# A change to a kernel

A Trainium2 kernel in Tile. Each change is traced through the code before it is run; then its result is given, and at the end why.

## The reference

~~~python
import jax, jax.numpy as jnp
from jax import lax
import numpy as np
D_MODEL = 1024
BATCH = 1
SEQ = 512
DEPTH = 1
POOL_WIDTH = D_MODEL // 2
POOL_GROUPS = 4
POOL_GROUP_WIDTH = POOL_WIDTH // POOL_GROUPS
POOL_WINDOWS = (2, 4, 8, 16)
CONV_WIDTH = D_MODEL // 2
CONV_KERNEL = 31
N_BRANCHES = 2
IN_WIDTH = POOL_WIDTH + 2 * CONV_WIDTH + N_BRANCHES * D_MODEL
PEER_HEADS = 8
PEER_KEY_DIM = 256
PEER_HALF_DIM = PEER_KEY_DIM // 2
N_KEYS = 128
N_EXPERTS = N_KEYS * N_KEYS
PEER_TOPK_HALF = 16
PEER_TOPK = 16
PEER_CHUNK = 128
N_MOD = 6
EPS = 1e-6
kernel_name = "hybrid_pool_conformer_peer_adaln"
def rmsnorm(x, g):
    xf = x.astype(jnp.float32)
    y = xf * lax.rsqrt(jnp.mean(xf * xf, axis=-1, keepdims=True) + EPS)
    return (y * g.astype(jnp.float32)).astype(x.dtype)
def layernorm(x, g, b):
    xf = x.astype(jnp.float32)
    mu = jnp.mean(xf, axis=-1, keepdims=True)
    var = jnp.mean(jnp.square(xf - mu), axis=-1, keepdims=True)
    y = (xf - mu) * lax.rsqrt(var + EPS)
    return (y * g.astype(jnp.float32) + b.astype(jnp.float32)).astype(x.dtype)
def causal_window_mean(xg, w):
    s = xg.shape[1]
    xf = xg.astype(jnp.float32)
    cs = jnp.cumsum(xf, axis=1)
    shifted = jnp.pad(cs, ((0, 0), (w, 0), (0, 0)))[:, :s]
    count = jnp.minimum(jnp.arange(1, s + 1), w).astype(jnp.float32)[None, :, None]
    return ((cs - shifted) / count).astype(xg.dtype)
def pool_branch(p, pool_w, pool_scale, pool_up):
    b, s, _ = p.shape
    pooled = jnp.concatenate(
        [causal_window_mean(p[..., i * POOL_GROUP_WIDTH:(i + 1) * POOL_GROUP_WIDTH], w)
         for i, w in enumerate(POOL_WINDOWS)], axis=-1)
    mixed = (pooled - p).reshape(b, s, POOL_GROUPS, POOL_GROUP_WIDTH)
    mixed = jnp.einsum('bsgc,gcd->bsgd', mixed, pool_w).reshape(b, s, POOL_WIDTH)
    return (mixed * pool_scale) @ pool_up
def conformer_branch(a, dw_kernel, dw_bias, ln_g, ln_b, conv_out):
    glu = a[..., :CONV_WIDTH] * jax.nn.sigmoid(a[..., CONV_WIDTH:])
    y = lax.conv_general_dilated(
        glu, dw_kernel[:, None, :].astype(glu.dtype), window_strides=(1,),
        padding=[(CONV_KERNEL - 1, 0)], dimension_numbers=('NWC', 'WIO', 'NWC'),
        feature_group_count=CONV_WIDTH) + dw_bias
    y = layernorm(y, ln_g, ln_b)
    y = y * jax.nn.sigmoid(y)
    return y @ conv_out
def peer(h, w_query, keys_1, keys_2, expert_u, expert_v):
    b, s, d = h.shape
    flat = h.reshape(b * s // PEER_CHUNK, PEER_CHUNK, d)
    def chunk_fn(hc):
        q = (hc @ w_query).reshape(PEER_CHUNK, PEER_HEADS, PEER_KEY_DIM)
        s1 = jnp.einsum('chk,nk->chn', q[..., :PEER_HALF_DIM], keys_1)
        s2 = jnp.einsum('chk,nk->chn', q[..., PEER_HALF_DIM:], keys_2)
        v1, i1 = lax.top_k(s1, PEER_TOPK_HALF)
        v2, i2 = lax.top_k(s2, PEER_TOPK_HALF)
        cand = (v1[..., :, None] + v2[..., None, :]).reshape(PEER_CHUNK, PEER_HEADS, -1)
        cand_idx = (i1[..., :, None] * N_KEYS + i2[..., None, :]).reshape(PEER_CHUNK, PEER_HEADS, -1)
        top_s, pos = lax.top_k(cand, PEER_TOPK)
        experts = jnp.take_along_axis(cand_idx, pos, axis=-1)
        gate = jax.nn.softmax(top_s.astype(jnp.float32), axis=-1).astype(hc.dtype)
        u = jnp.take(expert_u, experts, axis=0)
        act = jax.nn.gelu(jnp.einsum('chkd,cd->chk', u, hc))
        v = jnp.take(expert_v, experts, axis=0)
        return jnp.einsum('chk,chkd->cd', gate * act, v)
    return lax.map(chunk_fn, flat).reshape(b, s, d)
def setup_inputs(seed: int = 0) -> dict:
    key = jax.random.key(seed)
    ks = jax.random.split(key, 24)
    def nrm(k, shape, scale):
        return jax.random.normal(k, shape, jnp.float32) * scale
    def gain(k, shape):
        return 1.0 + 0.05 * jax.random.normal(k, shape, jnp.float32)
    L = DEPTH
    return {
        "x": nrm(ks[0], (BATCH, SEQ, D_MODEL), 1.0),
        "c": nrm(ks[1], (BATCH, D_MODEL), 1.0),
        "ada_w": nrm(ks[2], (L, D_MODEL, N_MOD * D_MODEL), 0.5 * D_MODEL ** -0.5),
        "ada_b": nrm(ks[3], (L, N_MOD * D_MODEL), 0.01),
        "norm1_g": gain(ks[4], (L, D_MODEL)),
        "w_in": nrm(ks[5], (L, D_MODEL, IN_WIDTH), D_MODEL ** -0.5),
        "b_in": nrm(ks[6], (L, IN_WIDTH), 0.01),
        "pool_w": nrm(ks[7], (L, POOL_GROUPS, POOL_GROUP_WIDTH, POOL_GROUP_WIDTH), POOL_GROUP_WIDTH ** -0.5),
        "pool_scale": gain(ks[8], (L, POOL_WIDTH)),
        "pool_up": nrm(ks[9], (L, POOL_WIDTH, D_MODEL), POOL_WIDTH ** -0.5),
        "dw_kernel": nrm(ks[10], (L, CONV_KERNEL, CONV_WIDTH), CONV_KERNEL ** -0.5),
        "dw_bias": nrm(ks[11], (L, CONV_WIDTH), 0.01),
        "conv_ln_g": gain(ks[12], (L, CONV_WIDTH)),
        "conv_ln_b": nrm(ks[13], (L, CONV_WIDTH), 0.01),
        "conv_out": nrm(ks[14], (L, CONV_WIDTH, D_MODEL), CONV_WIDTH ** -0.5),
        "w_out": nrm(ks[15], (L, D_MODEL, D_MODEL), D_MODEL ** -0.5),
        "norm2_g": gain(ks[16], (L, D_MODEL)),
        "w_query": nrm(ks[17], (L, D_MODEL, PEER_HEADS * PEER_KEY_DIM), D_MODEL ** -0.5),
        "sub_keys_1": nrm(ks[18], (L, N_KEYS, PEER_HALF_DIM), PEER_HALF_DIM ** -0.5),
        "sub_keys_2": nrm(ks[19], (L, N_KEYS, PEER_HALF_DIM), PEER_HALF_DIM ** -0.5),
        "expert_u": nrm(ks[20], (L, N_EXPERTS, D_MODEL), D_MODEL ** -0.5),
        "expert_v": nrm(ks[21], (L, N_EXPERTS, D_MODEL), PEER_HEADS ** -0.5),
        "final_g": gain(ks[22], (D_MODEL,)),
    }
def reference(x, c, ada_w, ada_b, norm1_g, w_in, b_in, pool_w, pool_scale, pool_up,
              dw_kernel, dw_bias, conv_ln_g, conv_ln_b, conv_out, w_out, norm2_g,
              w_query, sub_keys_1, sub_keys_2, expert_u, expert_v, final_g):
    c_act = jax.nn.silu(c)
    for l in range(DEPTH):
        mod = c_act @ ada_w[l] + ada_b[l]
        shift1, scale1, gate1, shift2, scale2, gate2 = [
            m[:, None, :] for m in jnp.split(mod, N_MOD, axis=-1)]
        h = rmsnorm(x, norm1_g[l]) * (1.0 + scale1) + shift1
        proj = h @ w_in[l] + b_in[l]
        p = proj[..., :POOL_WIDTH]
        a = proj[..., POOL_WIDTH:POOL_WIDTH + 2 * CONV_WIDTH]
        g = proj[..., POOL_WIDTH + 2 * CONV_WIDTH:]
        y_pool = pool_branch(p, pool_w[l], pool_scale[l], pool_up[l])
        y_conv = conformer_branch(a, dw_kernel[l], dw_bias[l], conv_ln_g[l], conv_ln_b[l], conv_out[l])
        merged = jax.nn.sigmoid(g[..., :D_MODEL]) * y_pool + jax.nn.sigmoid(g[..., D_MODEL:]) * y_conv
        x = x + gate1 * (merged @ w_out[l])
        h2 = rmsnorm(x, norm2_g[l]) * (1.0 + scale2) + shift2
        x = x + gate2 * peer(h2, w_query[l], sub_keys_1[l], sub_keys_2[l], expert_u[l], expert_v[l])
    return rmsnorm(x, final_g)
_drawn_inputs = setup_inputs
def setup_inputs(seed=0):
    import zlib
    import numpy as np
    out = dict(_drawn_inputs(seed))
    spreads = {}
    factors = {'ada_b': 5.793,
     'norm1_g': 4.995,
     'b_in': 32.221,
     'pool_scale': 6.507,
     'dw_bias': 53.14,
     'conv_ln_g': 48.409,
     'conv_ln_b': 64.0,
     'norm2_g': 22.096}
    for name, (base, spread) in spreads.items():
        noise = np.random.default_rng([zlib.crc32(name.encode()), seed]).standard_normal(out[name].shape)
        drawn = base * np.exp(spread * noise) if base else spread * noise
        out[name] = __import__('jax').numpy.asarray(drawn.astype(out[name].dtype))
    for name, factor in factors.items():
        out[name] = (out[name] * factor).astype(out[name].dtype)
    return out
~~~

## The kernel

This version passes the check below. Parts that the changes do not touch are left out, as marked.

~~~python
from contextlib import ExitStack
import concourse.bass as bass
import concourse.tile as tile
from concourse import mybir
from concourse.masks import make_identity
F32 = mybir.dt.float32
F16 = mybir.dt.float16
I32 = mybir.dt.int32
U32 = mybir.dt.uint32
AF = mybir.ActivationFunctionType
OP = mybir.AluOpType
AX = mybir.AxisListType
PSUM = bass.MemoryType.PSUM
P = 128
T = 512
D = 1024
NDC = D // P
NH = 8
TOPK = 16
HK = NH * TOPK
NB = 128
NA = T - NB
NTILE = 128
KCONV = 31
EPS = 1e-6
WS = 256.0
IWS = 1.0 / WS
VS = 64.0
GS = 4096.0
TG = 8
TST = 16
NS = 49
LAG, SPEND, DB, HOLD, VX = 3, 1.1, 3, 4, 1
LASTN = 3
TV = 4
SW = 0.9
WSP = 0.5
BU, BV = 2.75, 0.9
STAIR = [TOPK // (a + 1) for a in range(TOPK)]
NCAND = sum(STAIR)
STARTS = [sum(STAIR[:a]) for a in range(TOPK)]
COLS = {}
_n = 0
for _name, _w in (("c", 8), ("ada_b", 48), ("norm1_g", 8), ("norm2_g", 8), ("b_in", 28),
                  ("pool_scale", 4), ("dw_bias", 4), ("conv_ln_g", 4), ("conv_ln_b", 4),
                  ("dw_kernel", 4 * KCONV)):
    COLS[_name] = (_n, _w)
    _n += _w
NCOLS = _n
def body(tc, xt, cols, c_row, ada_t, win, pool_w, pup, cvo, wout, wq, keys, ut, un, vn, fg, out, dbg=None):
    nc = tc.nc
    V, A, G, PE, SP = nc.vector, nc.scalar, nc.gpsimd, nc.tensor, nc.sync
    es = ExitStack()
    const = es.enter_context(tc.tile_pool(name="const", bufs=1))
    stream = es.enter_context(tc.tile_pool(name="stream", bufs=1))
    dram = es.enter_context(tc.tile_pool(name="dram", bufs=1, space=bass.MemoryType.DRAM))
    ps_s = es.enter_context(tc.tile_pool(name="ps_s", bufs=2, space=PSUM))
    es.enter_context(tc.manual_schedule())
    def dump(name, ap):
        if dbg is not None and name in dbg:
            SP.dma_start(dbg[name], ap)
    def bc_row(ap, n):
        return bass.AP(tensor=ap.tensor, offset=ap.offset, ap=[[0, P], [1, n]])
    colt = const.tile([P, NCOLS], F32, name="colt")
    SP.dma_start(colt, cols)
    def col(name):
        o, w = COLS[name]
        return colt[:, o:o + w]
    ident = const.tile([P, P], F32, name="ident")
    make_identity(nc, ident)
    identh = const.tile([P, P], F16, name="identh")
    V.tensor_copy(identh, ident)
    ones_d = const.tile([P, P], F32, name="ones_d")
    V.memset(ones_d, 1.0 / D)
    ones_c = const.tile([P, P], F32, name="ones_c")
    V.memset(ones_c, 1.0 / 512)
    eps = const.tile([P, 1], F32, name="eps")
    V.memset(eps, EPS)
    keyt = const.tile([P, 2, P], F32, name="keyt")
    h2hi = const.tile([P, NDC, T], F16, name="h2hi")
    h2lo = const.tile([P, NDC, T], F16, name="h2lo")
    h2b = const.tile([P, D], F32, name="h2b")
    gate2 = const.tile([P, D], F32, name="gate2")
    x1d = dram.tile([T // P, P, D], F32, name="x1d")
    wd = dram.tile([NA // TST, P, P, TST], F32, name="wd")
    def load_unit(src, bufs=4, pool=None):
        f = (pool or stream).tile([P, 1024], F32, name="unit_f", tag="f32", bufs=bufs)
        SP.dma_start(f, src)
        return f
    def split_unit(f, scale, bufs=4, pool=None):
        pool = pool or stream
        hi = pool.tile([P, 1024], F16, name="unit_hi", tag="hi", bufs=bufs)
        lo = pool.tile([P, 1024], F16, name="unit_lo", tag="lo", bufs=bufs)
        A.activation(hi, f, AF.Copy, scale=scale)
        V.scalar_tensor_tensor(lo, f, scale, hi, op0=OP.mult, op1=OP.subtract)
        return hi, lo
# ... lines 97 to 99 left out
    loaded, halves, used = {}, {}, [0]
    def run_ahead(n, nl=4, ns=3):
        for j in range(n, min(n + nl, len(units))):
            if j not in loaded:
                loaded[j] = load_unit(units[j])
        for j in range(n, min(n + ns, len(units))):
            if j not in halves:
                halves[j] = split_unit(loaded[j], WS)
    def next_unit():
        n = used[0]
        used[0] += 1
        run_ahead(n)
        return halves.pop(n)
    fill = []
    def spend(us, width=1):
        k = 0
        while us > 0 and fill:
            g = fill[k % min(width, len(fill))]
            try:
                us -= next(g)
                k += 1
            except StopIteration:
                fill.remove(g)
        return us
    def mm3(o, a, b, start, stop):
        PE.matmul(o, a[0], b[0], start=start, stop=False)
        PE.matmul(o, a[0], b[1], start=False, stop=False)
        PE.matmul(o, a[1], b[0], start=False, stop=stop)
    xs_ = ExitStack()
    xp = xs_.enter_context(tc.tile_pool(name="xp", bufs=1, side="right"))
    x_t = xp.tile([P, NDC, T], F32, name="x_t")
    fs = ExitStack()
    front = fs.enter_context(tc.tile_pool(name="front", bufs=1))
    psf = fs.enter_context(tc.tile_pool(name="psf", bufs=1, space=PSUM))
    def ps():
        return psf.tile([P, 512], F32, name="mm", tag="mm", bufs=4)
    def dense(rhs, p=None):
        hi, lo = next_unit()
        p = ps()
        for k in range(NDC):
            s = slice(k * P, (k + 1) * P)
            mm3(p, (hi[:, s], lo[:, s]), (rhs[0][:, k], rhs[1][:, k]), k == 0, k == NDC - 1)
        return p
    crow = front.tile([P, D], F32, name="crow")
    SP.dma_start(crow, bc_row(c_row, D))
    for k in range(NDC):
        SP.dma_start(x_t[:, k], xt[:, k])
    A.activation(crow, crow, AF.Silu)
    mods = [const.tile([P, NDC], F32, name=f"mod{b}") for b in range(6)]
    sig = front.tile([P, 16, T], F32, name="sig")
    pn1 = psf.tile([P, 512], F32, name="ssq", tag="st", bufs=2)
    for k in range(NDC):
        sq = front.tile([P, 512], F32, name="sq", tag="sql", bufs=4)
        A.activation(sq, x_t[:, k], AF.Square)
        PE.matmul(pn1, ones_d, sq, start=(k == 0), stop=(k == NDC - 1))
    rstd = front.tile([P, 512], F32, name="rstd")
    A.activation(rstd, pn1, AF.Sqrt, bias=eps)
    shift1, a1 = mods[0], mods[1]
    for u in range(2 * NDC):
        f = load_unit(ada_t[u])
        b, j = divmod(u, NDC)
        V.scalar_tensor_tensor(f, f, 1.0, crow, op0=OP.mult, op1=OP.mult, accum_out=mods[b][:, j:j + 1])
        if u == 7:
            V.tensor_tensor(shift1, shift1, col("ada_b")[:, 0:8], op=OP.add)
            V.reciprocal(rstd, rstd)
        if u >= 8:
            V.tensor_tensor(sig[:, u - 8], x_t[:, u - 8], rstd, op=OP.mult)
    V.tensor_tensor(a1, a1, col("ada_b")[:, 8:16], op=OP.add)
    V.scalar_tensor_tensor(a1, a1, 1.0, col("norm1_g"), op0=OP.add, op1=OP.mult)
    run_ahead(0, ns=0)
    def modulate(acol, scol, hi, lo, n):
        for k in range(NDC + 1):
            if k < NDC:
                A.activation(hi[:, k], sig[:, k], AF.Identity, scale=acol[:, k:k + 1], bias=scol[:, k:k + 1])
                V.tensor_scalar(sig[:, k], sig[:, k], acol[:, k:k + 1], scol[:, k:k + 1], op0=OP.mult, op1=OP.add)
            if k:
                V.tensor_tensor(lo[:, k - 1], sig[:, k - 1], hi[:, k - 1], op=OP.subtract)
            if k in (1, 4):
                run_ahead(n, nl=1 + k // 4, ns=1 + k // 4)
    hhi = front.tile([P, NDC, T], F16, name="hhi")
    hlo = front.tile([P, NDC, T], F16, name="hlo")
    modulate(a1, shift1, hhi, hlo, 0)
    dump("hhi", hhi)
    bin_ = col("b_in")
    yc = front.tile([P, 4, T], F32, name="yc")
    dwk = front.tile([P, 4 * KCONV], F32, name="dwk")
    V.tensor_scalar(dwk, col("dw_kernel"), IWS, None, op0=OP.mult)
    bws = front.tile([P, 4], F32, name="bws")
    V.tensor_scalar(bws, bin_[:, 4:8], WS, None, op0=OP.mult)
    PADC = KCONV - 1
    pw = front.tile([P, 4, P], F32, name="pw")
    SP.dma_start(pw, pool_w)
    SP.dma_start(keyt, keys)
    rec = front.tile([P, 4, 16], F32, name="rec")
    for q in range(4):
        for i in range(16):
            G.memset(rec[:, q, i:i + 1], 1.0 / min(i + 1, 2 << q))
    mxhi = front.tile([P, 4, T], F16, name="mxhi")
    mxlo = front.tile([P, 4, T], F16, name="mxlo")
    ychi = front.tile([P, 4, T], F16, name="ychi")
    yclo = front.tile([P, 4, T], F16, name="yclo")
    def conv(q, g):
        y = yc[:, q]
        V.tensor_scalar(y, g[:, 0:T], dwk[:, q * KCONV:q * KCONV + 1], col("dw_bias")[:, q:q + 1],
                        op0=OP.mult, op1=OP.add)
        yield 0.6
        for i in range(1, KCONV):
            V.scalar_tensor_tensor(y, g[:, i:i + T], dwk[:, q * KCONV + i:q * KCONV + i + 1], y,
                                   op0=OP.mult, op1=OP.add)
            yield 0.68
    def windows(q, p):
        pt = front.tile([P, 16 + T], F32, name="pt", bufs=2)
        G.memset(pt[:, :16], 0.0)
        A.activation(pt[:, 16:], p, AF.Identity, scale=IWS, bias=bin_[:, q:q + 1])
        cur, step = pt, 1
        while step < (2 << q):
            nx = front.tile([P, 16 + T], F32, name="win%d" % step, tag="pwa" if step in (1, 4) else "pwb", bufs=1)
            if 4 * step <= (2 << q):
                G.memset(nx[:, :16], 0.0)
            G.tensor_tensor(nx[:, 16:], cur[:, 16:], cur[:, 16 - step:16 - step + T], op=OP.add)
            cur, step = nx, 2 * step
        return cur, pt
    def pooled(q, cur, pt):
        df = front.tile([P, T], F32, name="df", tag="df", bufs=2)
        V.scalar_tensor_tensor(df, cur[:, 16:], 0.5 / (1 << q), pt[:, 16:], op0=OP.mult, op1=OP.subtract)
        V.tensor_tensor(df[:, :16], cur[:, 16:32], rec[:, q], op=OP.mult)
        V.tensor_tensor(df[:, :16], df[:, :16], pt[:, 16:32], op=OP.subtract)
        return df
    def pool_map(q, df):
        pm = ps()
        PE.matmul(pm, pw[:, q], df, start=True, stop=True)
        A.activation(mxhi[:, q], pm, AF.Copy, scale=col("pool_scale")[:, q:q + 1])
        V.scalar_tensor_tensor(mxlo[:, q], pm, col("pool_scale")[:, q:q + 1], mxhi[:, q],
                               op0=OP.mult, op1=OP.subtract)
    nada = [2 * NDC]
    adaf = []
    def ada_load():
        if nada[0] < 6 * NDC:
            f = front.tile([P, D], F32, name="ada_f", tag="ada_f", bufs=3)
            SP.dma_start(f, ada_t[nada[0]])
            adaf.append((nada[0], f))
            nada[0] += 1
    def ada_step():
        if adaf:
            u, f = adaf.pop(0)
            b, j = divmod(u, NDC)
            G.tensor_tensor(f, f, crow, op=OP.mult)
            A.activation(f, f, AF.Copy, accum_out=mods[b][:, j:j + 1])
            if j == NDC - 1:
                G.tensor_tensor(mods[b], mods[b], col("ada_b")[:, b * 8:(b + 1) * 8], op=OP.add)
    lnorm = {}
    def ln_mean():
        pmu = psf.tile([P, 512], F32, name="mu", tag="st", bufs=2)
        for q in range(4):
            PE.matmul(pmu, ones_c, yc[:, q], start=(q == 0), stop=(q == 3))
        for q in range(4):
            V.tensor_tensor(yc[:, q], yc[:, q], pmu, op=OP.subtract)
        lnorm["sq"] = []
        for q in range(4):
            sq = front.tile([P, 512], F32, name="sql", tag="sql", bufs=4)
            A.activation(sq, yc[:, q], AF.Square)
            lnorm["sq"].append(sq)
    def ln_var():
        pv = psf.tile([P, 512], F32, name="var", tag="st", bufs=2)
        for q in range(4):
            PE.matmul(pv, ones_c, lnorm["sq"][q], start=(q == 0), stop=(q == 3))
        lnorm["r"] = front.tile([P, 512], F32, name="rstdc", tag="rstd")
        A.activation(lnorm["r"], pv, AF.Sqrt, bias=eps)
        V.reciprocal(lnorm["r"], lnorm["r"])
        for q in range(4):
            V.tensor_tensor(yc[:, q], yc[:, q], lnorm["r"], op=OP.mult)
        for q in range(4):
            A.activation(yc[:, q], yc[:, q], AF.Silu, scale=col("conv_ln_g")[:, q:q + 1],
                         bias=col("conv_ln_b")[:, q:q + 1])
            A.activation(ychi[:, q], yc[:, q], AF.Copy)
            V.tensor_tensor(yclo[:, q], yc[:, q], ychi[:, q], op=OP.subtract)
    at = {}
    def after(n, f, *a):
        at.setdefault(n, []).append((f, a))
    gated, wins, dfs = {}, {}, {}
    ada_load()
    def do_df(q):
        dfs[q] = pooled(q, *wins[q])
    def do_map(q):
        pool_map(q, dfs[q])
    for n, j in enumerate(order):
        budget = 3.9
        p = dense((hhi, hlo))
        if 8 <= j < 12:
            sg = gated[j - 8] = front.tile([P, T], F32, name="sg", bufs=2)
            A.activation(sg, p, AF.Sigmoid, scale=IWS, bias=bin_[:, j:j + 1])
        elif 4 <= j < 8:
            g = front.tile([P, PADC + T], F32, name="glu", bufs=4)
            G.memset(g[:, :PADC], 0.0)
            V.scalar_tensor_tensor(g[:, PADC:], p, bws[:, j - 4:j - 3], gated[j - 4], op0=OP.add, op1=OP.mult)
            fill.append(conv(j - 4, g))
            budget -= 0.7
        elif j < 4:
            wins[j] = windows(j, p)
            after(n + 2, do_df, j)
            after(n + 4, do_map, j)
        else:
            A.activation(sig[:, j - 12], p, AF.Sigmoid, scale=IWS, bias=bin_[:, j:j + 1])
        for f, a in at.get(n, []):
            f(*a)
# ... lines 305 to 307 left out
        spend(budget, 2)
        if not fill and n > 12 and "c" not in lnorm:
            lnorm["c"] = n
            after(n + 2, ln_mean)
            after(n + 4, ln_var)
# ... lines 313 to 318 left out
    def half(rhs):
        hi, lo = next_unit()
        r = []
        for jj in range(2):
            p = ps()
            for k in range(4):
                s = slice(k * 256 + jj * P, k * 256 + (jj + 1) * P)
                mm3(p, (hi[:, s], lo[:, s]), (rhs[0][:, k], rhs[1][:, k]), k == 0, k == 3)
            r.append(p)
        return r
    for u in range(4):
        for jj, p in enumerate(half((mxhi, mxlo))):
            j = 2 * u + jj
            V.scalar_tensor_tensor(sig[:, j], p, IWS, sig[:, j], op0=OP.mult, op1=OP.mult)
        for f, a in at.get(nu + u, []):
            f(*a)
        ada_step()
        ada_load()
    mghi, mglo = hhi, hlo
    for u in range(4):
        for jj, p in enumerate(half((ychi, yclo))):
            j = 2 * u + jj
            m = front.tile([P, T], F32, name="m", tag="sql", bufs=4)
            V.scalar_tensor_tensor(m, p, IWS, sig[:, 8 + j], op0=OP.mult, op1=OP.mult)
            G.tensor_tensor(m, m, sig[:, j], op=OP.add)
            A.activation(mghi[:, j], m, AF.Copy)
            V.tensor_tensor(mglo[:, j], m, mghi[:, j], op=OP.subtract)
        ada_step()
        ada_load()
    while adaf or nada[0] < 6 * NDC:
        ada_step()
        ada_load()
    gate1, shift2, a2 = mods[2], mods[3], mods[4]
    V.tensor_scalar(gate1, gate1, IWS, None, op0=OP.mult)
    V.scalar_tensor_tensor(a2, a2, 1.0, col("norm2_g"), op0=OP.add, op1=OP.mult)
    pn2 = psf.tile([P, 512], F32, name="ssq2", tag="st", bufs=2)
    sqs = {}
    for j in range(NDC + 1):
        if j < NDC:
            p = dense((mghi, mglo))
            V.scalar_tensor_tensor(x_t[:, j], p, gate1[:, j:j + 1], x_t[:, j], op0=OP.mult, op1=OP.add)
            sqs[j] = front.tile([P, 512], F32, name="sq2", tag="sql", bufs=4)
            A.activation(sqs[j], x_t[:, j], AF.Square)
        if j:
            PE.matmul(pn2, ones_d, sqs[j - 1], start=(j == 1), stop=(j == NDC))
    dump("x1t", x_t)
    rstd2 = front.tile([P, 512], F32, name="rstd2", tag="rstd")
    A.activation(rstd2, pn2, AF.Sqrt, bias=eps)
    V.reciprocal(rstd2, rstd2)
    for k in range(NDC):
        V.tensor_tensor(sig[:, k], x_t[:, k], rstd2, op=OP.mult)
    modulate(a2, shift2, h2hi, h2lo, used[0])
    fs.close()
    ring = es.enter_context(tc.tile_pool(name="ring", bufs=1, reuse_waits="tile"))
    bsel = es.enter_context(tc.tile_pool(name="bsel", bufs=1, reuse_waits="tile"))
    eidx = bsel.tile([P, HK], I32, name="eidx")
    bgate = bsel.tile([P, HK], F32, name="bgate")
    pre = bsel.tile([P, HK], F32, name="pre")
    rs = ExitStack()
    sel = rs.enter_context(tc.tile_pool(name="sel", bufs=1, reuse_waits="tile"))
    psr = rs.enter_context(tc.tile_pool(name="psr", bufs=1, space=PSUM))
    S = {}
    cur = {}
    def u_steps(n):
        while n > 0:
            if not cur:
                cur.update(i=len(S), k=0, w=next_unit(), p=ps_s.tile([P, NA], F32, name="s_ps", tag="s_ps", bufs=2))
            k = cur["k"]
            hi, lo = cur["w"]
            s = slice(k * P, (k + 1) * P)
            mm3(cur["p"], (hi[:, s], lo[:, s]), (h2hi[:, k, NB:], h2lo[:, k, NB:]), k == 0, k == NDC - 1)
            cur["k"] += 1
            n -= 1
            if cur["k"] == NDC:
                sg = ring.tile([P, NA], F32, name="s_sb", tag="s_sb", bufs=NS)
                A.activation(sg, cur["p"], AF.Gelu_apprx_tanh, scale=IWS)
                S[cur["i"]] = sg
                cur.clear()
    i16 = sel.tile([P, TOPK, NH], F16, name="i16")
    for j in range(TOPK):
        G.memset(i16[:, j], float(j))
    i128 = sel.tile([P, P, TG], F16, name="i128")
    G.iota(i128, pattern=[[1, P], [0, TG]], base=0, channel_multiplier=0,
           allow_small_or_imprecise_dtypes=True)
    vals = [[sel.tile([P, NH, TOPK], F32, name=f"v{t}{s}") for s in range(2)] for t in range(4)]
    idxs = [[sel.tile([P, NH, TOPK], U32, name=f"i{t}{s}") for s in range(2)] for t in range(4)]
    def natural(src, dst, hf):
        p = psr.tile([P, 4, P], F32, name="nat", tag="w", bufs=3)
        for k in range(4):
            src(p[:, k], hf * 4 + k)
        A.activation(dst, p.rearrange("p a b -> p (a b)"), AF.Copy)
    def x1_piece(t, hf):
        xs = xp.tile([P, 512], F32, name="xs", bufs=2)
        natural(lambda o, k: PE.transpose(o, x_t[:, k, t * P:(t + 1) * P], ident), xs, hf)
        SP.dma_start(x1d[t, :, hf * 512:(hf + 1) * 512], xs)
    def h2_piece(hf):
        def src(o, k):
            PE.matmul(o, h2hi[:, k, 0:P], identh, start=True, stop=False)
            PE.matmul(o, h2lo[:, k, 0:P], identh, start=False, stop=True)
        natural(src, h2b[:, hf * 512:(hf + 1) * 512], hf)
    def gate_piece(hf):
        def src(o, k):
            gb = xp.tile([P, P], F32, name="gb", bufs=2)
            A.activation(gb, mods[5][:, k:k + 1].to_broadcast([P, P]), AF.Copy)
            PE.matmul(o, gb, ident, start=True, stop=True)
        natural(src, gate2[:, hf * 512:(hf + 1) * 512], hf)
    pieces = [(x1_piece, (t, hf)) for t in range(4) for hf in range(2)]
    pieces += [(f, (hf,)) for f in (h2_piece, gate_piece) for hf in range(2)]
    def top16(ch, sc):
        hd, hf = divmod(ch, 2)
        vi = [(vals[t][hf], idxs[t][hf], wqp.tile([P, P], F32, name="s2", bufs=4)) for t in range(4)]
        for t, (v, ix, s2) in enumerate(vi):
            V.max(v[:, hd, 0:8], sc[:, t])
        for t, (v, ix, s2) in enumerate(vi):
            V.max_index(ix[:, hd, 0:8], v[:, hd, 0:8], sc[:, t])
        for t, (v, ix, s2) in enumerate(vi):
            V.match_replace(s2, v[:, hd, 0:8], sc[:, t], -3.0e38)
        for t, (v, ix, s2) in enumerate(vi):
            V.max(v[:, hd, 8:16], s2)
        for t, (v, ix, s2) in enumerate(vi):
            V.max_index(ix[:, hd, 8:16], v[:, hd, 8:16], s2)
    top = sel.tile([P, 4, NH, TOPK], F32, name="top")
    pos = sel.tile([P, 4, NH, TOPK], U32, name="pos")
    def select(h0, t):
        v1, v2 = [v[:, h0:h0 + 4] for v in vals[t]]
        cand = sel.tile([P, 4, NCAND], F32, name="cand", bufs=2)
        def add(a0, na, nb, o0):
            o = cand[:, :, o0:o0 + na * nb].rearrange("p h (a b) -> p h a b", b=nb)
            V.tensor_tensor(o, v1[:, :, a0:a0 + na].unsqueeze(3).to_broadcast([P, 4, na, nb]),
                            v2[:, :, None, 0:nb].to_broadcast([P, 4, na, nb]), op=OP.add)
        for a in range(5):
            add(a, 1, STAIR[a], STARTS[a])
        add(5, 3, 2, STARTS[5])
        add(8, 8, 1, STARTS[8])
        yield 0.8
        hs = range(4)
        s2 = [sel.tile([P, NCAND], F32, name="c2", bufs=8) for h in hs]
# ... lines 456 to 469 left out
        yield 0.5
    wqs = ExitStack()
    wqp = wqs.enter_context(tc.tile_pool(name="wqp", bufs=1, reuse_waits="tile"))
    qs = {}
    for ch in range(17):
        if ch < 16:
            hi, lo = next_unit()
            p = psr.tile([P, 512], F32, name="q_ps", tag="q", bufs=2)
            for k in range(NDC):
                s = slice(k * P, (k + 1) * P)
                mm3(p, (hi[:, s], lo[:, s]), (h2hi[:, k], h2lo[:, k]), k == 0, k == NDC - 1)
            qs[ch] = wqp.tile([P, 512], F32, name="qs", bufs=2)
            A.activation(qs[ch], p, AF.Copy, scale=IWS)
        if ch:
            p2 = psr.tile([P, 4, P], F32, name="sc_ps", tag="sc", bufs=1)
            for t in range(4):
                PE.matmul(p2[:, t], qs[ch - 1][:, t * P:(t + 1) * P], keyt[:, (ch - 1) % 2], start=True, stop=True)
            sc = wqp.tile([P, 4, P], F32, name="sc", bufs=3)
            A.activation(sc, p2, AF.Copy)
            top16(ch - 1, sc)
        if ch == 8:
            for t in range(4):
                fill.append(select(0, t))
        spend(SW)
        if pieces:
            f, a = pieces.pop(0)
            f(*a)
    assert not pieces
    dump("h2b", h2b)
    wqs.close()
    xs_.close()
    aT = sel.tile([P, 2, NA], F16, name="aT")
    gT = sel.tile([P, 2, NA], F16, name="gT")
    gL = sel.tile([P, NA], F32, name="gL")
    ss_ = ExitStack()
    sel2 = ss_.enter_context(tc.tile_pool(name="sel2", bufs=1, side="right", reuse_waits="tile"))
    def tree_sum(x, n):
        while n > 1:
            h = n // 2
            V.tensor_tensor(x[:, 0:h], x[:, 0:h], x[:, n - h:n], op=OP.add)
            n = n - h
            yield 0.07 + n * HK / 1024 * 0.55
    late = []
    slot = 0
    ex = sel2.tile([P, 4, NH, TOPK], F32, name="ex")
    sm = sel2.tile([P, 4, NH], F32, name="sm")
    gt = sel2.tile([P, 4, HK], F32, name="gt")
    def softmax():
        tv = top.rearrange("p t h k -> p (t h) k")
        V.tensor_tensor(ex.rearrange("p t h k -> p (t h) k"), tv, tv[:, :, 0:1].to_broadcast([P, 4 * NH, TOPK]),
                        op=OP.subtract)
        late.append((exps, (), slot))
        yield 0.6
    def exps():
        A.activation(ex, ex, AF.Exp)
        fill.insert(0, gates())
    def gates():
        sv = sm.rearrange("p t h -> p (t h)")
        V.tensor_reduce(sv, ex.rearrange("p t h k -> p (t h) k"), axis=AX.X, op=OP.add)
        V.reciprocal(sv, sv)
        yield 0.9
        for t in range(4):
            o = bgate if t == 0 else gt[:, t]
            V.tensor_tensor(o.rearrange("p (k h) -> p k h", h=NH), ex[:, t].rearrange("p h k -> p k h"),
                            sm[:, t, None, :].to_broadcast([P, TOPK, NH]), op=OP.mult)
            done.add(t)
            yield 0.2
    done = set()
    def decode(t, sel2):
        pf = sel2.tile([P, HK], F16, name="pf", bufs=2 if t else 1)
        V.tensor_copy(pf.rearrange("p (k h) -> p k h", h=NH), pos[:, t].rearrange("p h k -> p k h"))
        ge = sel2.tile([P, 15, HK], F16, name="ge", tag="ge", bufs=DB if t else 1)
# ... lines 542 to 547 left out
        gi = sel2.tile([P, HK], I32, name="gi", bufs=2 if t else 1)
        ra = sel2.tile([P, 2, HK], F16, name="ra", bufs=2 if t else 1)
        V.tensor_copy(gi, ge[:, 0])
        yield 0.15
        V.tensor_single_scalar(gi, gi, 6, op=OP.arith_shift_right)
# ... lines 553 to 559 left out
        it = sel2.tile([P, 2, HK], F16, name="it", bufs=3 if t else 1)
        for s in range(2):
            ixh = sel2.tile([P, TOPK, NH], F16, name="ixh", bufs=2 if t else 1)
            V.tensor_copy(ixh, idxs[t][s].rearrange("p h a -> p a h"))
            eq = sel2.tile([P, TOPK, HK], F16, name="eq", tag="ge", bufs=DB if t else 1)
# ... lines 565 to 575 left out
        if t == 0:
            ef = sel2.tile([P, HK], F32, name="ef", bufs=1)
# ... lines 578 to 583 left out
    def turn(t, it):
        c0 = (t - 1) * P
        assert t in done
        for s in range(2):
            pt_ = psr.tile([P, P], F16, name="tp", tag="q", bufs=2)
            PE.transpose(pt_, it[:, s], identh)
            A.activation(aT[:, s, c0:c0 + P], pt_, AF.Copy)
        pt_ = psr.tile([P, P], F32, name="tpg", tag="sc", bufs=1)
        PE.transpose(pt_, gt[:, t], ident)
        A.activation(gT[:, 0, c0:c0 + P], pt_, AF.Copy, scale=GS)
        V.scalar_tensor_tensor(gL[:, c0:c0 + P], pt_, GS, gT[:, 0, c0:c0 + P], op0=OP.mult, op1=OP.subtract)
        A.activation(gT[:, 1, c0:c0 + P], gL[:, c0:c0 + P], AF.Copy)
    def one_hots(g):
        t0 = g * TG
        o1, o2, oh = [wpool.tile([P, P, TG], F16, name=n, bufs=2) for n in ("o1", "o2", "oh")]
        ol = wpool.tile([P, P, TV], F16, name="ol", bufs=2)
        la = wpool.tile([P, TG - TV, P], F16, name="la", bufs=2)
        def bc(ap, n=TG):
            return ap[:, None, t0:t0 + n].to_broadcast([P, P, n])
        V.tensor_tensor(o2, bc(aT[:, 1]), i128, op=OP.is_equal)
        V.tensor_tensor(o1, bc(aT[:, 0]), i128, op=OP.is_equal)
        V.tensor_tensor(oh, o2, bc(gT[:, 0]), op=OP.mult)
        V.tensor_tensor(ol, o2[:, :, 0:TV], bc(gT[:, 1], TV), op=OP.mult)
        return o1, o2, oh, ol, la
    def lows(g, o):
        t0 = g * TG
        for t in range(TV, TG):
            A.activation(o[4][:, t - TV], o[1][:, :, t], AF.Copy, scale=gL[:, t0 + t:t0 + t + 1])
    wst = [None]
    def w_build(g, o):
        o1, o2, oh, ol, la = o
        t0 = g * TG
        if t0 % TST == 0:
            wst[0] = wpool.tile([P, P, TST], F32, name="wst", bufs=2)
        for q in range(TG // 4):
            p = psr.tile([P, 4, P], F32, name="w_ps", tag="w", bufs=3)
# ... lines 620 to 627 left out
    def selection():
        for t in range(4):
            yield from select(4, t)
        yield from softmax()
        fill.append(decodes(1, 3))
        fill.append(decodes(2))
    def decodes(*ts):
        for t in ts:
            yield from decode(t, sel2)
    fill.append(selection())
    slot = 0
    while fill or late:
# ... lines 640 to 644 left out
        if slot > 1:
            spend(SPEND, 2)
    ss_.close()
    fill.append(decode(0, sel))
    ws_ = ExitStack()
    wpool = ws_.enter_context(tc.tile_pool(name="wpool", bufs=1, side="right", reuse_waits="tile"))
    NG = NA // TG
# ... lines 652 to 655 left out
    for g in range(NG):
        nxt = one_hots(g + 1) if g + 1 < NG else None
        n = left[0] // (NG - g)
        left[0] -= n
        u_steps(n)
        w_build(g, hots)
        if nxt:
            lows(g + 1, nxt)
        owed = spend(owed + WSP)
        hots = nxt
    assert not fill
    u_steps((NS - len(S)) * NDC - cur.get("k", 0))
    ws_.close()
    rs.close()
    main = es.enter_context(tc.tile_pool(name="main", bufs=1, reuse_waits="tile"))
    psv = es.enter_context(tc.tile_pool(name="psv", bufs=1, space=PSUM))
    bw = main.tile([P, HK], F32, name="bw")
    bacc = main.tile([P, D], F32, name="bacc")
    acc = [[psv.tile([P, 512], F32, name=f"acc{t}{h}") for h in range(2)] for t in range(NA // P)]
    W8 = 8
    NBUF = 4
    def gather(n):
        t = main.tile([P, D], F32, name="gat", tag="gat", bufs=NBUF)
        k = n % HK
        G.indirect_dma_start(out=t, out_offset=None, in_=un if n < HK else vn,
                             in_offset=bass.IndirectOffsetOnAxis(ap=eidx[:, k:k + 1], axis=0))
        return t
    gat = {}
    def b_step(n):
        for m in range(n, min(n + NBUF, 2 * HK)):
            if m not in gat:
                gat[m] = gather(m)
        t = gat.pop(n)
        gat[n] = None
        if n < HK:
            V.scalar_tensor_tensor(t, t, 1.0, h2b, op0=OP.mult, op1=OP.mult, accum_out=pre[:, n:n + 1])
            return
        k = n - HK
        if k == 0:
# ... lines 695 to 699 left out
    vl, vs, gs, wr = {}, {}, {}, {}
    def v_ahead(i, nl, ns):
        own = len(S) < NTILE or i == 0
        if not own:
            nl, ns = nl + VX, ns + VX
        for j in range(i, min(i + nl, NTILE)):
            if j not in vl:
                vl[j] = load_unit(vn[j * P:(j + 1) * P, :], bufs=2, pool=main) if own else \
                    load_unit(vn[j * P:(j + 1) * P, :])
        for j in range(i, min(i + ns, NTILE)):
            if j not in vs:
                vs[j] = split_unit(vl[j], VS, bufs=3, pool=main) if own else split_unit(vl[j], VS)
    def w_load(b):
        if b < NTILE // W8 and b not in wr:
            wr[b] = main.tile([P, NA // TST, W8, TST], F32, name="wr", bufs=2)
            SP.dma_start(wr[b].rearrange("p c i t -> p c (i t)"),
                         wd[:, :, b * W8:(b + 1) * W8, :].rearrange("c p i t -> p c (i t)"))
    def g_tile(i):
        if i >= NTILE:
            return
        g = main.tile([P, NA], F32, name="g", bufs=2)
        V.tensor_tensor(g.rearrange("p (c t) -> p c t", t=TST), S[i].rearrange("p (c t) -> p c t", t=TST),
                        wr[i // W8][:, :, i % W8, :], op=OP.mult)
        ghi = main.tile([P, NA], F16, name="ghi", bufs=3)
        glo = main.tile([P, NA], F16, name="glo", bufs=3)
        A.activation(ghi, g, AF.Copy)
        V.tensor_tensor(glo, g, ghi, op=OP.subtract)
        gs[i] = ghi, glo
    def rows_out(t):
        x = xr[t]
        y = main.tile([P, D], F32, name="y", tag="gat", bufs=NBUF)
        sq = main.tile([P, D], F32, name="ysq", tag="gat", bufs=NBUF)
        r = main.tile([P, 2], F32, name="rsd", bufs=2)
# ... lines 733 to 756 left out
    def v_mul(i, t, st, sp):
        vhi, vlo = vs[i]
        ghi, glo = gs[i]
        ts_ = slice(t * P, (t + 1) * P)
        for h in range(2):
            PE.matmul(acc[t][h], ghi[:, ts_], vhi[:, h * 512:(h + 1) * 512], start=st, stop=False)
            PE.matmul(acc[t][h], ghi[:, ts_], vlo[:, h * 512:(h + 1) * 512], start=False, stop=False)
        for h in range(2):
            PE.matmul(acc[t][h], glo[:, ts_], vhi[:, h * 512:(h + 1) * 512], start=False, stop=sp)
# ... lines 766 to 786 left out
    xr = {t: main.tile([P, D], F32, name="xr", tag="f32", bufs=2) for t in (0, 1)}
# ... lines 788 to 801 left out
    def colv(v):
        return v.reshape(-1, P).T
    def lhs_units(w):
        n = w.shape[1] // P
        return w.reshape(NDC, P, n, P).transpose(2, 1, 0, 3).reshape(n, P, D)
    def half_units(w):
        return w.reshape(4, P, 4, 256).transpose(2, 1, 0, 3).reshape(4, P, D)
# ... lines 809 to 829 left out
def kernel(**inputs):
    import concourse.bacc as bacc
    from concourse.bass_utils import run_bass_kernel_spmd
    arrays = layouts(inputs)
    nc = bacc.Bacc("TRN2", target_bir_lowering=False, num_devices=1)
    aps = {k: nc.dram_tensor(k, v.shape, mybir.dt.from_np(v.dtype), kind="ExternalInput").ap()
           for k, v in arrays.items()}
    out = nc.dram_tensor("out", (T, D), F32, kind="ExternalOutput").ap()
    with tile.TileContext(nc, schedule_with_timeline_sim=True) as tc:
        body(tc, out=out, **aps)
    r = run_bass_kernel_spmd(nc, [arrays], core_ids=[0])
    return r.results[0]["out"].reshape(1, T, D)
~~~

## The check

Each version is built for the chip and then run in the instruction-level simulator with its race detector on. The run must end, and the outputs must be finite and agree with the reference within bounds. A version can fail by a data race, a semaphore race, a deadlock, NaN or inf, wrong values, a read of memory that it has not written, or a refusal by the build. The simulator fills memory that was never written with NaN and refuses most reads of bytes that still belong to an earlier tile. Tile gives a tile its slot at its first write; tiles of one tag take their slots in the order in which the code first writes them, while other ready work may be reordered; a deadlock over slots is found when the kernel is built.

## Change 1, to the kernel above

~~~diff
--- before.py
+++ after.py
@@ -34,7 +34,11 @@
 LASTN = 3
 TV = 4
 SW = 0.9
-WSP = 0.5
+WSP = 0.3
+ADAB = 3
+FU = 3
+NPC = 6
+POOLK = (1, 3, 5, 7)
 BU, BV = 2.75, 0.9
 STAIR = [TOPK // (a + 1) for a in range(TOPK)]
 NCAND = sum(STAIR)
@@ -130,7 +134,8 @@
     x_t = xp.tile([P, NDC, T], F32, name="x_t")
     fs = ExitStack()
     front = fs.enter_context(tc.tile_pool(name="front", bufs=1))
-    psf = fs.enter_context(tc.tile_pool(name="psf", bufs=1, space=PSUM))
+    pfs = ExitStack()
+    psf = pfs.enter_context(tc.tile_pool(name="psf", bufs=1, space=PSUM))
     def ps():
         return psf.tile([P, 512], F32, name="mm", tag="mm", bufs=4)
     def dense(rhs, p=None):
@@ -154,34 +159,67 @@
         PE.matmul(pn1, ones_d, sq, start=(k == 0), stop=(k == NDC - 1))
     rstd = front.tile([P, 512], F32, name="rstd")
     A.activation(rstd, pn1, AF.Sqrt, bias=eps)
-    shift1, a1 = mods[0], mods[1]
-    for u in range(2 * NDC):
-        f = load_unit(ada_t[u])
-        b, j = divmod(u, NDC)
-        V.scalar_tensor_tensor(f, f, 1.0, crow, op0=OP.mult, op1=OP.mult, accum_out=mods[b][:, j:j + 1])
-        if u == 7:
-            V.tensor_tensor(shift1, shift1, col("ada_b")[:, 0:8], op=OP.add)
-            V.reciprocal(rstd, rstd)
-        if u >= 8:
-            V.tensor_tensor(sig[:, u - 8], x_t[:, u - 8], rstd, op=OP.mult)
-    V.tensor_tensor(a1, a1, col("ada_b")[:, 8:16], op=OP.add)
-    V.scalar_tensor_tensor(a1, a1, 1.0, col("norm1_g"), op0=OP.add, op1=OP.mult)
-    run_ahead(0, ns=0)
-    def modulate(acol, scol, hi, lo, n):
-        for k in range(NDC + 1):
+    def load_ada(u):
+        f = front.tile([P, D], F32, name="ada_f", tag="ada_f", bufs=ADAB)
+        SP.dma_start(f, ada_t[u])
+        return f
+    def modulate(k, acol, scol, r, hi, lo):
+        V.scalar_tensor_tensor(sig[:, k], x_t[:, k], acol[:, k:k + 1], r, op0=OP.mult, op1=OP.mult)
+        A.activation(hi[:, k], sig[:, k], AF.Identity, bias=scol[:, k:k + 1])
+        V.scalar_tensor_tensor(lo[:, k], sig[:, k], scol[:, k:k + 1], hi[:, k], op0=OP.add, op1=OP.subtract)
+    def first_units(n, psum, rhs, per_chunk):
+        for j in range(n):
+            run_ahead(0 if not used[0] else used[0], nl=j + 1, ns=0)
+        outs = [psum() for _ in range(n)]
+        n0 = used[0]
+        used[0] += n
+        for k in range(NDC + n):
             if k < NDC:
-                A.activation(hi[:, k], sig[:, k], AF.Identity, scale=acol[:, k:k + 1], bias=scol[:, k:k + 1])
-                V.tensor_scalar(sig[:, k], sig[:, k], acol[:, k:k + 1], scol[:, k:k + 1], op0=OP.mult, op1=OP.add)
-            if k:
-                V.tensor_tensor(lo[:, k - 1], sig[:, k - 1], hi[:, k - 1], op=OP.subtract)
-            if k in (1, 4):
-                run_ahead(n, nl=1 + k // 4, ns=1 + k // 4)
+                per_chunk(k)
+            for j in range(n):
+                c = k - 1 - j
+                if 0 <= c < NDC:
+                    hi, lo = halves[n0 + j]
+                    s = slice(c * P, (c + 1) * P)
+                    mm3(outs[j], (hi[:, s], lo[:, s]), (rhs[0][:, c], rhs[1][:, c]), c == 0, c == NDC - 1)
+        for j in range(n):
+            halves.pop(n0 + j)
+        return outs
+    yc = front.tile([P, 4, T], F32, name="yc")
     hhi = front.tile([P, NDC, T], F16, name="hhi")
     hlo = front.tile([P, NDC, T], F16, name="hlo")
-    modulate(a1, shift1, hhi, hlo, 0)
+    shift1, a1 = mods[0], mods[1]
+    early = {}
+    def start_load(j):
+        if j < NDC:
+            for b in range(2):
+                n = (2 * j + b) % 6
+                f = sig[:, 8 + 2 * n:10 + 2 * n] if n < 4 else yc[:, 2 * n - 8:2 * n - 6]
+                f = early[b, j] = f.rearrange("p a b -> p (a b)")
+                SP.dma_start(f, ada_t[b * NDC + j])
+    for j in range(3):
+        start_load(j)
+    def start_chunk(k):
+        run_ahead(0, nl=min(k + 1, FU + 1), ns=min(k, FU))
+        for b in range(2):
+            f = early.pop((b, k))
+            m = mods[b][:, k:k + 1]
+            if b == 1 and k in POOLK:
+                G.tensor_tensor(f, f, crow, op=OP.mult)
+                A.activation(f, f, AF.Copy, accum_out=m)
+            else:
+                V.scalar_tensor_tensor(f, f, 1.0, crow, op0=OP.mult, op1=OP.mult, accum_out=m)
+        start_load(k + 3)
+        s = slice(k, k + 1)
+        V.tensor_tensor(shift1[:, s], shift1[:, s], col("ada_b")[:, s], op=OP.add)
+        V.tensor_tensor(a1[:, s], a1[:, s], col("ada_b")[:, 8 + k:9 + k], op=OP.add)
+        if k == 0:
+            V.reciprocal(rstd, rstd)
+        V.scalar_tensor_tensor(a1[:, s], a1[:, s], 1.0, col("norm1_g")[:, s], op0=OP.add, op1=OP.mult)
+        modulate(k, a1, shift1, rstd, hhi, hlo)
+    firsts = first_units(FU, ps, (hhi, hlo), start_chunk)
     dump("hhi", hhi)
     bin_ = col("b_in")
-    yc = front.tile([P, 4, T], F32, name="yc")
     dwk = front.tile([P, 4 * KCONV], F32, name="dwk")
     V.tensor_scalar(dwk, col("dw_kernel"), IWS, None, op0=OP.mult)
     bws = front.tile([P, 4], F32, name="bws")
@@ -235,9 +273,7 @@
     adaf = []
     def ada_load():
         if nada[0] < 6 * NDC:
-            f = front.tile([P, D], F32, name="ada_f", tag="ada_f", bufs=3)
-            SP.dma_start(f, ada_t[nada[0]])
-            adaf.append((nada[0], f))
+            adaf.append((nada[0], load_ada(nada[0])))
             nada[0] += 1
     def ada_step():
         if adaf:
@@ -250,8 +286,11 @@
     lnorm = {}
     def ln_mean():
         pmu = psf.tile([P, 512], F32, name="mu", tag="st", bufs=2)
-        for q in range(4):
-            PE.matmul(pmu, ones_c, yc[:, q], start=(q == 0), stop=(q == 3))
+        ys = front.tile([P, 512], F32, name="ys", tag="sql", bufs=4)
+        G.tensor_tensor(ys, yc[:, 0], yc[:, 1], op=OP.add)
+        G.tensor_tensor(ys, ys, yc[:, 2], op=OP.add)
+        PE.matmul(pmu, ones_c, ys, start=True, stop=False)
+        PE.matmul(pmu, ones_c, yc[:, 3], start=False, stop=True)
         for q in range(4):
             V.tensor_tensor(yc[:, q], yc[:, q], pmu, op=OP.subtract)
         lnorm["sq"] = []
@@ -259,10 +298,12 @@
             sq = front.tile([P, 512], F32, name="sql", tag="sql", bufs=4)
             A.activation(sq, yc[:, q], AF.Square)
             lnorm["sq"].append(sq)
+            if q in (1, 2):
+                G.tensor_tensor(lnorm["sq"][0], lnorm["sq"][0], sq, op=OP.add)
     def ln_var():
         pv = psf.tile([P, 512], F32, name="var", tag="st", bufs=2)
-        for q in range(4):
-            PE.matmul(pv, ones_c, lnorm["sq"][q], start=(q == 0), stop=(q == 3))
+        PE.matmul(pv, ones_c, lnorm["sq"][0], start=True, stop=False)
+        PE.matmul(pv, ones_c, lnorm["sq"][3], start=False, stop=True)
         lnorm["r"] = front.tile([P, 512], F32, name="rstdc", tag="rstd")
         A.activation(lnorm["r"], pv, AF.Sqrt, bias=eps)
         V.reciprocal(lnorm["r"], lnorm["r"])
@@ -284,7 +325,7 @@
         pool_map(q, dfs[q])
     for n, j in enumerate(order):
         budget = 3.9
-        p = dense((hhi, hlo))
+        p = firsts[n] if n < FU else dense((hhi, hlo))
         if 8 <= j < 12:
             sg = gated[j - 8] = front.tile([P, T], F32, name="sg", bufs=2)
             A.activation(sg, p, AF.Sigmoid, scale=IWS, bias=bin_[:, j:j + 1])
@@ -353,21 +394,41 @@
     V.scalar_tensor_tensor(a2, a2, 1.0, col("norm2_g"), op0=OP.add, op1=OP.mult)
     pn2 = psf.tile([P, 512], F32, name="ssq2", tag="st", bufs=2)
     sqs = {}
-    for j in range(NDC + 1):
-        if j < NDC:
-            p = dense((mghi, mglo))
-            V.scalar_tensor_tensor(x_t[:, j], p, gate1[:, j:j + 1], x_t[:, j], op0=OP.mult, op1=OP.add)
-            sqs[j] = front.tile([P, 512], F32, name="sq2", tag="sql", bufs=4)
-            A.activation(sqs[j], x_t[:, j], AF.Square)
-        if j:
-            PE.matmul(pn2, ones_d, sqs[j - 1], start=(j == 1), stop=(j == NDC))
+    for j in range(NDC):
+        p = dense((mghi, mglo))
+        V.scalar_tensor_tensor(x_t[:, j], p, gate1[:, j:j + 1], x_t[:, j], op0=OP.mult, op1=OP.add)
+        sqs[j] = front.tile([P, 512], F32, name="sq2", tag="sql", bufs=4) if j else yc[:, 0]
+        A.activation(sqs[j], x_t[:, j], AF.Square)
+        if 0 < j < NDC - 1:
+            G.tensor_tensor(sqs[0], sqs[0], sqs[j], op=OP.add)
+    PE.matmul(pn2, ones_d, sqs[0], start=True, stop=False)
+    PE.matmul(pn2, ones_d, sqs[NDC - 1], start=False, stop=True)
     dump("x1t", x_t)
     rstd2 = front.tile([P, 512], F32, name="rstd2", tag="rstd")
     A.activation(rstd2, pn2, AF.Sqrt, bias=eps)
     V.reciprocal(rstd2, rstd2)
-    for k in range(NDC):
-        V.tensor_tensor(sig[:, k], x_t[:, k], rstd2, op=OP.mult)
-    modulate(a2, shift2, h2hi, h2lo, used[0])
+    pfs.close()
+    prs = ExitStack()
+    psr = prs.enter_context(tc.tile_pool(name="psr", bufs=1, space=PSUM))
+    def natural(src, dst, hf):
+        p = psr.tile([P, 4, P], F32, name="nat", tag="w", bufs=3)
+        for k in range(4):
+            src(p[:, k], hf * 4 + k)
+        A.activation(dst, p.rearrange("p a b -> p (a b)"), AF.Copy)
+    def x1_piece(t, hf):
+        xs = xp.tile([P, 512], F32, name="xs", bufs=2)
+        natural(lambda o, k: PE.transpose(o, x_t[:, k, t * P:(t + 1) * P], ident), xs, hf)
+        SP.dma_start(x1d[t, :, hf * 512:(hf + 1) * 512], xs)
+    pieces = [(x1_piece, (t, hf)) for t in range(4) for hf in range(2)]
+    for _ in range(NPC):
+        f, a = pieces.pop(0)
+        f(*a)
+    def second_chunk(k):
+        run_ahead(used[0] - 2, nl=4, ns=min(2 + k, 4))
+        modulate(k, a2, shift2, rstd2, h2hi, h2lo)
+    def q_tile():
+        return psr.tile([P, 512], F32, name="q_ps", tag="q", bufs=2)
+    firsts = first_units(2, q_tile, (h2hi, h2lo), second_chunk)
     fs.close()
     ring = es.enter_context(tc.tile_pool(name="ring", bufs=1, reuse_waits="tile"))
     bsel = es.enter_context(tc.tile_pool(name="bsel", bufs=1, reuse_waits="tile"))
@@ -376,7 +437,6 @@
     pre = bsel.tile([P, HK], F32, name="pre")
     rs = ExitStack()
     sel = rs.enter_context(tc.tile_pool(name="sel", bufs=1, reuse_waits="tile"))
-    psr = rs.enter_context(tc.tile_pool(name="psr", bufs=1, space=PSUM))
     S = {}
     cur = {}
     def u_steps(n):
@@ -402,15 +462,6 @@
            allow_small_or_imprecise_dtypes=True)
     vals = [[sel.tile([P, NH, TOPK], F32, name=f"v{t}{s}") for s in range(2)] for t in range(4)]
     idxs = [[sel.tile([P, NH, TOPK], U32, name=f"i{t}{s}") for s in range(2)] for t in range(4)]
-    def natural(src, dst, hf):
-        p = psr.tile([P, 4, P], F32, name="nat", tag="w", bufs=3)
-        for k in range(4):
-            src(p[:, k], hf * 4 + k)
-        A.activation(dst, p.rearrange("p a b -> p (a b)"), AF.Copy)
-    def x1_piece(t, hf):
-        xs = xp.tile([P, 512], F32, name="xs", bufs=2)
-        natural(lambda o, k: PE.transpose(o, x_t[:, k, t * P:(t + 1) * P], ident), xs, hf)
-        SP.dma_start(x1d[t, :, hf * 512:(hf + 1) * 512], xs)
     def h2_piece(hf):
         def src(o, k):
             PE.matmul(o, h2hi[:, k, 0:P], identh, start=True, stop=False)
@@ -422,7 +473,6 @@
             A.activation(gb, mods[5][:, k:k + 1].to_broadcast([P, P]), AF.Copy)
             PE.matmul(o, gb, ident, start=True, stop=True)
         natural(src, gate2[:, hf * 512:(hf + 1) * 512], hf)
-    pieces = [(x1_piece, (t, hf)) for t in range(4) for hf in range(2)]
     pieces += [(f, (hf,)) for f in (h2_piece, gate_piece) for hf in range(2)]
     def top16(ch, sc):
         hd, hf = divmod(ch, 2)
@@ -473,11 +523,14 @@
     qs = {}
     for ch in range(17):
         if ch < 16:
-            hi, lo = next_unit()
-            p = psr.tile([P, 512], F32, name="q_ps", tag="q", bufs=2)
-            for k in range(NDC):
-                s = slice(k * P, (k + 1) * P)
-                mm3(p, (hi[:, s], lo[:, s]), (h2hi[:, k], h2lo[:, k]), k == 0, k == NDC - 1)
+            if ch < 2:
+                p = firsts[ch]
+            else:
+                hi, lo = next_unit()
+                p = q_tile()
+                for k in range(NDC):
+                    s = slice(k * P, (k + 1) * P)
+                    mm3(p, (hi[:, s], lo[:, s]), (h2hi[:, k], h2lo[:, k]), k == 0, k == NDC - 1)
             qs[ch] = wqp.tile([P, 512], F32, name="qs", bufs=2)
             A.activation(qs[ch], p, AF.Copy, scale=IWS)
         if ch:
@@ -667,6 +720,7 @@
     u_steps((NS - len(S)) * NDC - cur.get("k", 0))
     ws_.close()
     rs.close()
+    prs.close()
     main = es.enter_context(tc.tile_pool(name="main", bufs=1, reuse_waits="tile"))
     psv = es.enter_context(tc.tile_pool(name="psv", bufs=1, space=PSUM))
     bw = main.tile([P, HK], F32, name="bw")
~~~

### Trace

1. The diff, in order.
 - Constants: `WSP` 0.5→0.3; new `ADAB`, `FU`, `NPC`, `POOLK`.
 - `psf` moves to its own stack `pfs`.
 - The start: ada rows staged in `sig[:, 8:16]` and `yc`; `modulate` per chunk; `first_units` interleaves 3 units over 3 "mm" banks.
 - `ada_load` goes through `load_ada`, same tag "ada_f", 3 slots.
 - `ln_mean`/`ln_var`: three of four terms summed on GpSimd; new `ys` in tag "sql".
 - `dense` replaced by `firsts[n]` for n<3.
 - Second norm: squares summed into `yc[:, 0]`.
 - `pfs` closed, `psr` opened under `prs`; six x1 pieces run before `fs.close()`; two query units interleaved in tag "q".
 - `ch < 2` takes `firsts`; `prs.close()` after `rs.close()`.

2. Staging slots. n=(2j+b)%6. j=0 gives 0,1 (sig 8:10, 10:12); j=1 gives 2,3 (12:14, 14:16); j=2 gives 4,5 (`yc` 0:2, 2:4); j=3 returns to 0,1. Each view is 2×512 contiguous F32, reshaped to 1024, the width of `ada_t[u]`. `start_load(k + 3)` reuses exactly the bytes of chunk k, and comes after both `early.pop((b, k))` consumers in program order, so Tile sees write-after-read on the same tile. At k=5, j=8 fails `j < NDC` and nothing is loaded. Pops for k=0..7 all have keys.

3. Does `modulate` overwrite staging? It writes `sig[:, k]`, k≤7; staging is rows 8 to 15. Disjoint. Conv's write to `yc` and the sigmoids' writes to `sig` come after `first_units`, on tracked tiles.

4. Who writes the columns read? For b=1 with k in (1,3,5,7), GpSimd multiplies f by `crow` in SBUF and ScalarE's `accum_out=m` writes `mods[1][:, k]`; otherwise VectorE writes it. Then `ada_b` columns k and 8+k are added: the right halves. `a1` becomes (1+scale)·g. `V.reciprocal(rstd, rstd)` runs at k=0 only, before the first `modulate`.

5. Values. sig = x·a·r, hi = f16(sig+shift), lo = (sig+shift)−hi. This is algebraically the old h. In the second use, `a2`, `shift2` and `rstd2` are all written earlier, and `x_t` is final.

6. Unit indices, first use. Before the loop, units 0,1,2 are loaded. k=0 splits none; k=1 splits 0 and PE uses `halves[0]`, c=0. k=2 splits 1, used at j=1, c=0. k=3 loads unit 3 and splits 2, used at j=2, c=0. k=8: j=0 has c=7, stop. k=10: j=2 has c=7, stop. Every output gets c=0..7 once. "hi" holds 3 of 4 slots. At n=3, `next_unit` returns 3: loads 4,5,6 take f32 slots of split units 0,1,2; split 3 takes the fourth hi slot; splits 4 and 5 wait for matmuls already emitted. There is no slot cycle.

7. PSUM groups. Three accumulations are open at once. The Trainium skill's PSUM page says a second `first_mm` in one bank × quadrant destroys the first group. Here each output is [P, 512] F32 = 2048 bytes, a whole bank with its own slot of four, so none is cleared. The same holds for the two "q" tiles.

8. Unit indices, second use. With u0=`used[0]`, the last dense did `run_ahead(u0-1)`, so u0 and u0+1 are split and loads reach u0+2. In `first_units` `used` becomes u0+2; `second_chunk` runs from `used[0] - 2` = u0: k=0 loads u0+3, k=1 splits u0+2, k=2 splits u0+3. The hi slots then hold exactly u0..u0+3, four. u0−1 is freed by its emitted matmuls. At ch=2, `next_unit` returns u0+2, matching the old unit for that chunk; split u0+4 waits for u0's last matmul, emitted before.

9. LayerNorm. `ys` = y0+y1+y2, then matmuls with `ys` and y3: all four. Squares: sq0 gains sq1 and sq2; sq3 goes alone. "sql" has four slots: `ys`, sq0..sq2, then sq3 in the slot of `ys` after its matmul, which the subtractions need anyway. Complete and free of a cycle.

10. Second norm. `sqs[0]` = `yc[:, 0]`; its old contents were last read for `ychi`/`yclo`. Adds run for j=1..6, and j=7 is a separate matmul. Eight squares counted once. GpSimd operands are all SBUF, as the skill's ban on PSUM for it requires.

11. PSUM capacity. `ps_s` 2 + `psf` 4+2 = 8. After `pfs.close()`, `psr` is w 3 + q 2 + sc 1 = 6, with `ps_s` 8. `prs.close()` precedes `psv`. Closing `front` with `psr` open crosses spaces; the stacks of SBUF and PSUM pools are separate, as `xs_.close()` beneath an open `psr` showed before.

12. SBUF while `front` lives beside `xs`, in bytes per partition.
 - const: 960+512+256+512+512+32+1024+8192+8192+4096+4096+192 = 28576.
 - stream: 16384+8192+8192 = 32768.
 - `x_t` 16384, `xs` 4096, `gb` 1024: 21504.
 - front: crow 4096, sig 32768, sql 8192, rstd 2048, hhi/hlo 16384, yc 8192, dwk 512, bws 32, pw 2048, rec 256, mx/yc halves 16384, pt 4224, pwa/pwb 4224, df 4096, ada_f 12288, sg 4096, glu 8704 = 128544.
 Total 211392 against 208 KiB = 212992 (the SBUF page gives ≈208 KiB usable). About 1,400 bytes remain, even counting `gb`. It fits, narrowly; the omitted lines 305 to 318 could add a tile.

13. Pieces. Six of eight x1 pieces run early, through "w" with 3 banks; they read final `x_t`. Two remain plus four, 6 ≤ 17 trips, so `assert not pieces` holds. `natural` is now defined before its users.

14. Does `WSP = 0.3` starve `decode(0, sel)` before `assert not fill`? NG=384/8=48, so the budget is 14.4 instead of 24. Visible costs: `tree_sum` over 15 or 16 rows gives 0.62+0.345+0.21+0.14≈1.31. Three such trees are 3.9; one compare on 1920 and up to two passes of 2048 per side, near 1 each if charged at the F16 rate, make about 5 more, small steps about 2 to 3. That is near 11 to 13, under 14.4. The decisive yields are in the left-out part of `decode`, and lines 652 to 655 are left out too, so this stays open on thin margin.

15. Weighing. No printed line breaks order, shape, bank or value. The riskiest new access is the ada rows landing in `sig[:, 8:16]` and `yc`, closed by `start_load(k + 3)` following the readers of chunk k. Residual risks are the margin of about 1,400 bytes and the spend total before `assert not fill`; both would be build refusals. The forecast is a pass.

Verdict before the run: it passes the check (chance of passing: 82 in 100).

### Result

The version passed the check.

## Why change 1 passed

A near version gave wrong values:

~~~text
output 0 (1, 512, 1024): relative error 4.160e-01 (under 2e-2 is asked for); farthest at (0, 486, 148): -7.714356422424316 for -0.9014317393302917
~~~

From that version to this one:

~~~diff
--- before.py
+++ after.py
@@ -194,15 +194,12 @@
         if j < NDC:
             for b in range(2):
-                n = (2 * j + b) % 5
-                if n < 3:
-                    early[b, j] = load_ada(b * NDC + j)
-                else:
-                    f = early[b, j] = yc[:, 2 * n - 6:2 * n - 4].rearrange("p a b -> p (a b)")
-                    SP.dma_start(f, ada_t[b * NDC + j])
-    start_load(0)
-    start_load(1)
+                n = (2 * j + b) % 6
+                f = sig[:, 8 + 2 * n:10 + 2 * n] if n < 4 else yc[:, 2 * n - 8:2 * n - 6]
+                f = early[b, j] = f.rearrange("p a b -> p (a b)")
+                SP.dma_start(f, ada_t[b * NDC + j])
+    for j in range(3):
+        start_load(j)
     def start_chunk(k):
         run_ahead(0, nl=min(k + 1, FU + 1), ns=min(k, FU))
-        start_load(k + 2)
         for b in range(2):
             f = early.pop((b, k))
@@ -213,4 +210,5 @@
             else:
                 V.scalar_tensor_tensor(f, f, 1.0, crow, op0=OP.mult, op1=OP.mult, accum_out=m)
+        start_load(k + 3)
         s = slice(k, k + 1)
         V.tensor_tensor(shift1[:, s], shift1[:, s], col("ada_b")[:, s], op=OP.add)
~~~

The riskiest spot is the staging of ada rows in `sig[:, 8:16]` and `yc`, where `n = (2 * j + b) % 6` gives three chunks of two rows six places. Chunk k+3 reuses exactly the places of chunk k, since 2(k+3)+b and 2k+b are equal mod 6. `start_load(k + 3)` stands after both `early.pop((b, k))` reads, so every row is read before its replacement is loaded.

The near version had five places and called `start_load(k + 2)` before those reads, so six rows were live in program order. Row (k+2, b=1) has index 2k+5, the place of (k, b=0). Where that place was an `ada_f` tile, each load got its own tile and Tile held the DMA until the reader finished. In `yc` it was a plain overwrite: at k=2 the place is 4, at k=4 it is 3. There `mods[0][:, 2]` was computed from `ada_t[12]` and `mods[0][:, 4]` from `ada_t[14]`. Those reads also multiplied the place by `crow` in place, so `mods[1][:, 4]` and `mods[1][:, 6]`, computed later from the same rows, had `crow` applied twice.

Two wrong shift columns and two wrong scale columns are finite and reach every token through `hhi`/`hlo`, which fits the 4.160e-01 error. The message names no buffer, so the tie rests on the code. The deciding rule is how Tile tracks accesses: dependencies follow program order, so an overwrite written before a read is ordered and reported only as wrong values.

On a chip. No chip run of this version is shown, and a pass in the simulator leaves that open.

The trace in hindsight. The forecast was right. Step 2 decided it: it compared the place of chunk k+3 with that of chunk k and put the load after both consumers, the very property the near version lacked. Step 14 rested on left-out lines of `decode` and on a guess at how many trees and compares they hold; the pass settles that `assert not fill` holds at 48 × 0.3 = 14.4. Step 12's total of 211392 bytes recounts correctly, and the pass settles the doubt about an unseen front tile exceeding the space.

To carry over. When a prefetch writes into hand-rotated slices of one tile instead of pool tiles, take the slice index modulo the number of places and check that the load which reuses a place is written after the last read of its old contents. Tile orders the accesses as written and does not restore the intended row.
